# A change to a kernel

A Trainium2 kernel in raw Bass for eight cores. Each change is traced through the code before it is run; then its result is given, and at the end why.

## The inputs

From the reference program:

~~~python
D_MODEL = 1024
BATCH = 4
SEQ = 4096
DEPTH = 2
GRID_W = 64
CTX_LEN = 256
POOL_WIDTH = 512
POOL_GROUPS = 4
POOL_GROUP_DIM = POOL_WIDTH // POOL_GROUPS
POOL_WINDOWS = (2, 4, 8, 16)
N_HEADS = 8
N_KV_HEADS = 2
HEAD_DIM = 64
Q_GROUP = N_HEADS // N_KV_HEADS
ATTN_WIDTH = N_HEADS * HEAD_DIM
KV_WIDTH = N_KV_HEADS * HEAD_DIM
MIX_WIDTH = POOL_WIDTH + ATTN_WIDTH
PROJ_WIDTH = POOL_WIDTH + ATTN_WIDTH + 2 * KV_WIDTH
WINDOW = 128
BLOCK = 128
ROPE_BASE = 10000.0
ROPE_AXIS_DIM = HEAD_DIM // 2
D_FF = 2816
N_MOD = 9
EPS = 1e-6
NEG_INF = -1e30
def setup_inputs(seed: int = 0) -> dict:
    key = jax.random.key(seed)
    ks = jax.random.split(key, 24)
    f32 = jnp.float32
    nrm = lambda k, shape, s: jax.random.normal(k, shape, f32) * s
    gain = lambda k, shape: 1.0 + 0.1 * jax.random.normal(k, shape, f32)
    return {
        "x": nrm(ks[0], (BATCH, SEQ, D_MODEL), 1.0),
        "c": nrm(ks[1], (BATCH, D_MODEL), 1.0),
        "ctx": nrm(ks[2], (BATCH, CTX_LEN, D_MODEL), 1.0),
        "c_ctx": nrm(ks[3], (D_MODEL,), 1.0),
        "w_mod": nrm(ks[4], (DEPTH, D_MODEL, N_MOD * D_MODEL), D_MODEL ** -0.5),
        "b_mod": nrm(ks[5], (DEPTH, N_MOD * D_MODEL), 0.02),
        "norm_ffn1": gain(ks[6], (DEPTH, D_MODEL)),
        "w_ffn1_in": nrm(ks[7], (DEPTH, D_MODEL, 2 * D_FF), D_MODEL ** -0.5),
        "w_ffn1_out": nrm(ks[8], (DEPTH, D_FF, D_MODEL), D_FF ** -0.5),
        "norm_mix": gain(ks[9], (DEPTH, D_MODEL)),
        "w_in": nrm(ks[10], (DEPTH, D_MODEL, PROJ_WIDTH), D_MODEL ** -0.5),
        "w_pool": nrm(ks[11], (DEPTH, POOL_GROUPS, POOL_GROUP_DIM, POOL_GROUP_DIM), POOL_GROUP_DIM ** -0.5),
        "pool_scale": gain(ks[12], (DEPTH, POOL_WIDTH)),
        "sink": nrm(ks[13], (DEPTH, N_HEADS), 1.0),
        "w_out": nrm(ks[14], (DEPTH, MIX_WIDTH, D_MODEL), MIX_WIDTH ** -0.5),
        "norm_ffn2": gain(ks[15], (DEPTH, D_MODEL)),
        "w_ffn2_in": nrm(ks[16], (DEPTH, D_MODEL, 2 * D_FF), D_MODEL ** -0.5),
        "w_ffn2_out": nrm(ks[17], (DEPTH, D_FF, D_MODEL), D_FF ** -0.5),
        "norm_final": gain(ks[18], (D_MODEL,)),
    }
~~~

## The kernel

This version passes the check below. Parts that the changes do not touch are left out, as marked.

~~~python
import numpy as np
from contextlib import ExitStack
import concourse.bass as bass
import concourse.mybir as mybir
from concourse.bass_utils import run_bass_kernel_spmd
F32 = mybir.dt.float32
BF16 = mybir.dt.bfloat16
AF = mybir.ActivationFunctionType
ALU = mybir.AluOpType
D = 1024
DFF = 2816
NJ = DFF // 128
# ... lines 13 to 15 left out
NCOL = 2560
CTX = 256
WCOLS = 512 + 128 + 256 + 512
EPS = 1e-6
DEPTH = 2
# ... lines 21 to 31 left out
    def view(self, off, dtype, shape):
        esz = 4 if dtype == F32 else 2
        n = int(np.prod(shape))
        assert off % 4 == 0 and off + n * esz <= self.nbytes, (off, n, esz, self.nbytes)
        ap = self.t[:, off // 4: off // 4 + (n * esz + 3) // 4]
        if dtype != F32:
            ap = ap.bitcast(dtype)
        if len(shape) == 2:
            ap = ap.rearrange("p (a b) -> p a b", a=shape[0])
        elif len(shape) == 3:
            ap = ap.rearrange("p (a b c) -> p a b c", a=shape[0], b=shape[1])
        return ap
def subtiles(n, step=512):
    out, off = [], 0
    while off < n:
        m = min(step, n - off)
        out.append((off, m))
        off += m
    return out
class Step:
    def __init__(self, kind):
        self.kind = kind
class Signal:
    def __init__(self, handle):
        self.sem, self.count = handle, 0
    def tick(self, by=1):
        self.count += by
        return self.sem, self.count
# ... lines 60 to 64 left out
    def lacks(self, ev):
        if ev is None or self.least.get(ev[0].name, 0) >= ev[1]:
            return False
        self.least[ev[0].name] = ev[1]
        return True
def build():
    nc = bass.Bass("TRN2", target_bir_lowering=False)
    es = ExitStack()
    with es:
# ... lines 74 to 83 left out
        win = din("win", [DEPTH, 128, 8, WCOLS])
        wout = din("wout", [DEPTH, 128, 8, D])
        wpoolT = din("wpoolT", [DEPTH, 128, 4, 128])
        pscale = din("pscale", [DEPTH, 128, 4])
# ... lines 88 to 93 left out
        A = Arena(nc, es, 212480, "arena")
        pos = [0]
        def alloc(dtype, shape, dma=False):
            esz = 4 if dtype == F32 else 2
            nb = int(np.prod(shape)) * esz
            al = 512 if dma else 64
            pos[0] = (pos[0] + al - 1) // al * al
            v = A.view(pos[0], dtype, shape)
            pos[0] += (nb + al - 1) // al * al
            return v
        hT = alloc(F32, [8, NCOL], dma=True)
# ... lines 105 to 109 left out
        ones = alloc(BF16, [128])
        sc = alloc(BF16, [8, 2])
        modraw_l = [alloc(F32, [72, 2]) for _ in range(2)]
# ... lines 113 to 119 stand in the diff
        rstd = alloc(F32, [512])
        pos[0] = (pos[0] + 511) // 512 * 512
        PH2 = pos[0]
        nTb = alloc(BF16, [8, 1280], dma=True)
# ... lines 124 to 132 left out
        pos[0] = PH2
        nTt = [alloc(BF16, [8, 256]) for _ in range(2)]
        cst = [alloc(F32, [2, 256]) for _ in range(2)]
        rt = [alloc(F32, [256]) for _ in range(2)]
        band = alloc(BF16, [4, 552])
# ... lines 138 to 159 stand in the diff
        mask_s = alloc(BF16, [2, 128])
        sinkl = alloc(BF16, [192])
        assert pos[0] <= A.nbytes, pos[0]
        ps = [es.enter_context(nc.psum_tensor("ps%d" % i, [128, 512], F32)) for i in range(8)]
        PA, PB, PY, PSS, PM = (0, 1), (2, 3), (4, 5), 6, 7
        SBANKS, PVBANKS, FILL = (0, 1, 2), (3, 4), (5, 6, 7)
        signals = {}
        def signal(name):
            signals[name] = Signal(es.enter_context(nc.semaphore(name)))
            return signals[name]
# ... lines 170 to 174 left out
        wm_in = [signal("wm_in%d" % s) for s in range(NWM)]
        out_sent = [signal("out_sent%d" % k) for k in range(8)]
# ... lines 177 to 183 stand in the diff
        mask_in, sinkl_in, band_in, win_in = [signal(s) for s in ("mask_in", "sinkl_in", "band_in", "win_in")]
        woup_in, wou_in, wpl_in, psc_in = [signal(s) for s in ("woup_in", "wou_in", "wpl_in", "psc_in")]
        esink_set, vones_set, wpl_scaled, fuse_mm, fused = [
# ... lines 187 to 193 stand in the diff
        plan = []
        def step(kind):
            st = Step(kind)
            plan.append(st)
            return st
        turn = {}
        def next_of(name, n):
            turn[name] = turn.get(name, -1) + 1
            return turn[name] % n
        emptied = [None] * 8
        h_final = {}
        def h_when(k, c0, n):
            when = [h_final[k, b] for b in range(c0 // 128, (c0 + n + 127) // 128) if (k, b) in h_final]
            if when:
                return max(when, key=lambda ev: ev[1])
            return (x_in[k].sem, 16) if c0 + n <= 512 else (x1_in.sem, 16) if c0 + n <= 1024 else (x2_in.sem, 16) if c0 + n <= 1280 else (x3_in.sem, 16)
        def run(fs):
            for f in fs:
                f()
# ... lines 213 to 277 left out
        sq_free, tmp_free = [None] * 2, [None] * 2
        norm_at = {"acc": None, "sumb": None, "rstd": None}
        nT_free = {}
        def square_step(k, c0, n, where=0):
            st = step("square")
            st.k, st.c0, st.n, st.where = k, c0, n, where
            st.h = h_when(k, c0, n)
            if k == 0:
                st.slot_free = norm_at["acc"]
                st.squared = squared.tick()
                return None
            st.slot = next_of("sq", 2)
            st.slot_free = sq_free[st.slot]
            st.squared = squared.tick()
            st.sumb_free = norm_at["sumb"] if k == 7 else None
# ... lines 293 to 298 stand in the diff
            st.bank_free = emptied[bank]
            norm_at["sumb"] = st.summed = summed.tick()
# ... lines 301 to 312 stand in the diff
                st.rstd, st.mod = tile["rstd"], scaled_at[k] if (l, i) == (0, 0) else scaled_ready[l, i]
                st.slot = next_of("tmp", 2)
# ... lines 315 to 341 stand in the diff
            added = resid_added.tick(len(st.parts))
            emptied[st.bank] = added
# ... lines 344 to 347 left out
        def seg_tiles(l, i, c0, sn):
            return [norm_tile(l, i, c0 + off, n, ("nT", off), lambda: PSS) for (off, n) in subtiles(sn)]
# ... lines 350 to 356 left out
        def ffn(l, f, i, segs, begin={}, after=(), extra=(), in_extra=(), then=None, skew=2):
# ... lines 358 to 365 left out
            for si, (c0, sn) in enumerate(segs):
                sts = subtiles(sn)
                lastseg = si + 1 == len(segs)
                side = list(in_extra) if lastseg else []
                planned = {}
                def load_ahead():
                    for j in range(NJ):
                        if (l, f, si, j) not in slot_of:
                            if j >= NAB and planned.get(j - NAB, 0) < len(sts):
                                return
                            load_ab_of(l, f, si, j)
                def ffn_in(j, off, n):
# ... lines 378 to 384 stand in the diff
                    st.sa_free, st.g_free = sa_free[st.p], g_free.get(off)
                    emptied[PA[st.p]] = st.silu = silu_done.tick()
# ... lines 387 to 440 left out
        utok_free, utok_at, k_at, v_at, q_at = [None] * 6, {}, {}, {}, {}
# ... lines 442 to 448 left out
        def mix_norm(l, h):
            c0, n = half_cols(h, l)
            return norm_tile(l, 1, c0, n, ("nTt%d" % (h % 2), 0), fill_bank)
# ... lines 452 to 458 stand in the diff
            load_cs(l, 0)
# ... lines 460 to 465 stand in the diff
            st.b, st.cs_free = h % 2, cs_free[h % 2]
            cs_at[h] = cs_in[h % 2].tick(16)
# ... lines 468 to 474 stand in the diff
            emptied[st.bank] = v_at[h] = v_set.tick()
# ... lines 476 to 486 left out
        def proj_u(l, h, tb):
            c0, n = half_cols(h, l)
            st = step("proj_u")
            st.b, st.tb, st.blk = h % 2, tb, c0 // 128 + tb
# ... lines 491 to 497 stand in the diff
            st = step("proj_q")
# ... lines 499 to 504 left out
        def pool(l, h, p, nb):
# ... lines 506 to 510 left out
            else:
                st.srcs = [(j0, 144, 0, 0, 136) if h == 1 else (j0, 0, 8, 0, 136)]
                if h > 1:
                    st.srcs.append((j0 - 1, 0, 136, 0, 8))
# ... lines 515 to 521 stand in the diff
            for s in st.srcs:
                utok_free[s[0] % 6] = st.full
# ... lines 524 to 611 left out
        def mix_out(l, h, d, n, half):
            st = step("mix_out")
            st.l, st.i, st.d, st.n, st.c0, st.b = l, 1, d, n, 256 * h, h % 2
            st.loaded, st.fused = mx["load"].wou, mx["fused"]
            st.bank = fill_bank()
# ... lines 617 to 650 stand in the diff
            def kv(h):
# ... lines 652 to 661 left out
            fuses = [(0.43, lambda g=g: fuse(l, g)) for g in range(4)]
            scales = [(0.0, pool_weights)]
# ... lines 664 to 670 left out
            end = 8 if last else 9
            halves = {}
# ... lines 673 to 696 stand in the diff
            nT_free["nT"] = (nT_free["nTt0"][0], nT_free["nTt1"][0], mx["pool_last"], cs_free[0], cs_free[1], rt_free[0])
            ab_free[:] = [mx["pool_last"]] * NAB
# ... lines 699 to 703 left out
        def final_tile(c0, n):
            tile = {}
            def square(k):
                tile["added"] = square_step(k, c0, n)
# ... lines 708 to 714 left out
                tile["rstd"] = rms_step(n, tile["added"], PSS)
            def scale(k, eng="dve"):
                st = step("final")
                st.k, st.c0, st.n, st.rstd, st.gain, st.eng, st.where = k, c0, n, tile["rstd"], tile["gain", k], eng, 0
# ... lines 719 to 722 left out
            tile["square"] = [lambda k=k: square(k) for k in range(8)]
            tile["rms"] = rms
            tile["scale"] = [lambda k=k: scale(k) for k in range(8)]
            return tile
        def final_last(tiles):
            state = {}
            def on_row(d, c0, n):
                w = tiles.index((c0, n))
                state["added", w] = square_step(d, c0, n, w)
# ... lines 732 to 737 stand in the diff
                for w, (c0, n) in enumerate(tiles):
# ... lines 739 to 745 stand in the diff
        def x_later(tile, after):
            st = step("x_later")
            st.tile, st.after = tile, after
            (x1_in, x2_in, x3_in)[tile].tick(16)
# ... lines 750 to 785 stand in the diff
            e.wait_ge(consts_set.sem, 1)
            e.wait_ge(silu_c.sem, 1)
            for st in plan:
# ... lines 789 to 798 left out
                elif st.kind == "mod_first":
                    if waited.lacks(st.loaded):
                        e.wait_ge(*st.loaded)
                    if waited.lacks(st.bank_free):
                        e.wait_ge(*st.bank_free)
                    for m in range(2):
                        for k in range(8):
# ... lines 806 to 812 stand in the diff
                        e.wait_ge(*st.added)
                    e.matmul(ps[st.bank][:, 0:st.n], ones, (sumb, sumb2)[st.where][:, 0:st.n],
                             start=True, stop=True).then_inc(summed.sem, 1)
# ... lines 816 to 823 stand in the diff
                        mm = e.matmul(ps[PA[st.p]][:, 0:st.n], wab_s[st.slot][:, 0, k, :],
# ... lines 825 to 832 left out
                elif st.kind == "ffn_out":
# ... lines 834 to 837 left out
                    if waited.lacks(st.bank_free):
                        e.wait_ge(*st.bank_free)
# ... lines 840 to 842 left out
                    mm.then_inc(out_full.sem, 1)
# ... lines 844 to 851 stand in the diff
                        for k in range(8):
# ... lines 853 to 869 left out
                elif st.kind == "proj_q":
                    if waited.lacks(st.bank_free):
                        e.wait_ge(*st.bank_free)
# ... lines 873 to 875 left out
                    mm.then_inc(q_full.sem, 1)
# ... lines 877 to 884 stand in the diff
                        g = 2 * st.p + gi
# ... lines 886 to 893 left out
                elif st.kind == "fuse":
                    if waited.lacks(st.loads.woup):
                        e.wait_ge(*st.loads.woup)
                    if waited.lacks(st.scaled):
                        e.wait_ge(*st.scaled)
# ... lines 899 to 905 stand in the diff
                        e.wait_ge(*st.q)
                    if waited.lacks(st.k):
                        e.wait_ge(*st.k)
                    if waited.lacks(st.bank_free):
                        e.wait_ge(*st.bank_free)
# ... lines 911 to 944 left out
        def scalar_program(e):
            waited = Waited()
            e.wait_ge(c_in.sem, 16)
# ... lines 948 to 954 stand in the diff
                    op = e.activation(to[:, 0:st.n], hT[:, st.k, st.c0:st.c0 + st.n],
                                      AF.Square).then_inc(squared.sem, 1)
                    if waited.lacks(st.h):
                        op._wait_ge(*st.h)
                elif st.kind == "rms":
                    r = (rstd, tmp_s[0])[st.where][:, 0:st.n]
                    if waited.lacks(st.rstd_free):
                        e.wait_ge(*st.rstd_free)
                    op = e.activation(r, ps[st.bank][:, 0:st.n], AF.Ln, bias=epsb[:, 0:1],
                                      scale=1.0 / D).then_inc(logged.sem, 1)
                    if waited.lacks(st.summed):
                        op._wait_ge(*st.summed)
# ... lines 967 to 973 stand in the diff
                        if waited.lacks(ev):
                            e.wait_ge(*ev)
                    to, off = {"nT": nTb, "nTt0": nTt[0], "nTt1": nTt[1]}[st.dst[0]], st.dst[1]
                    op = e.activation(to[:, st.k, off + st.off:off + st.off + st.n], tmp_s[st.slot][:, 0:st.n], AF.Identity,
                                      bias=modraw_l[st.l][:, 24 * st.i + st.k, st.s:st.s + 1],
                                      scale=Amod_l[st.l][:, st.i, st.k, st.s:st.s + 1]).then_inc(normed.sem, 1)
# ... lines 980 to 994 left out
                elif st.kind == "proj_v":
                    if waited.lacks(st.vones):
                        e.wait_ge(*st.vones)
# ... lines 998 to 1003 stand in the diff
                    if waited.lacks(st.pt_free):
                        e.wait_ge(*st.pt_free)
                    op = e.activation(PT[st.pt], ps[st.bank][:, :], AF.Exp, scale=0.125).then_inc(exped.sem, 1)
                    if waited.lacks(st.full):
                        op._wait_ge(*st.full)
# ... lines 1009 to 1023 left out
        def vector_program(e):
# ... lines 1025 to 1028 left out
            for st in plan:
# ... lines 1030 to 1058 left out
                elif st.kind == "mod_gate":
                    if waited.lacks(st.added):
                        e.wait_ge(*st.added)
                    e.tensor_scalar(gate_l[st.l][:, st.i], modraw_l[st.l][:, (3 * st.i + 2) * 8:(3 * st.i + 3) * 8, :],
                                    0.5 if st.i != 1 else 1.0, None, ALU.mult).then_inc(mod_set.sem, 1)
                elif st.kind == "scale":
                    if waited.lacks(st.rstd):
                        e.wait_ge(*st.rstd)
                    op = e.tensor_tensor(tmp_s[st.slot][:, 0:st.n], hT[:, st.k, st.a:st.a + st.n],
# ... lines 1068 to 1073 stand in the diff
                    if waited.lacks(st.g_free):
                        e.wait_ge(*st.g_free)
                    op = e.tensor_tensor(gTb[:, st.j, st.off:st.off + st.n], sa_s[st.p][:, 0:st.n], ps[PB[st.p]][:, 0:st.n],
                                         ALU.mult).then_inc(gated.sem, 1)
# ... lines 1078 to 1093 left out
                elif st.kind == "pool_weights":
                    if waited.lacks(st.loads.wpl):
                        e.wait_ge(*st.loads.wpl)
# ... lines 1097 to 1104 stand in the diff
                    for hf in range(2):
                        e.tensor_copy(wou[:, st.g, hf * 512:(hf + 1) * 512], ps[st.banks[hf]][:, :]).then_inc(fused.sem, 1)
                elif st.kind == "proj_k":
# ... lines 1108 to 1113 left out
                    if waited.lacks(st.full):
                        op._wait_ge(*st.full)
                    for (to, fr) in ((0, 64), (64, 0)):
                        e.tensor_tensor(rt[1][to:to + 64, 0:n], ps[st.bank][fr:fr + 64, 0:n], cs[to:to + 64, 1, 0:n],
                                        ALU.mult).then_inc(roped.sem, 1)
                    op = e.tensor_tensor(kT[:, st.g, st.c0:st.c0 + n], rt[0][:, 0:n], rt[1][:, 0:n],
# ... lines 1120 to 1126 stand in the diff
                    if waited.lacks(st.full):
                        op._wait_ge(*st.full)
# ... lines 1129 to 1142 left out
                elif st.kind == "pool":
                    if waited.lacks(st.out_free):
                        e.wait_ge(*st.out_free)
                    op = e.tensor_copy(mixcat[st.h % 2][:, 2 * st.p:2 * st.p + 2, 0:st.n],
                                       ps[st.bank][:, :].rearrange("p (g n) -> p g n", g=2)[:, :, 0:st.n]
# ... lines 1148 to 1161 stand in the diff
                        e.wait_ge(*st.full)
                    if waited.lacks(st.out_free):
# ... lines 1164 to 1177 left out
        def gpsimd_program(e):
            waited = Waited()
            for st in plan:
# ... lines 1181 to 1199 left out
                elif st.kind == "square" and st.k > 0:
                    total = (acc, tmp_s[1])[st.where]
# ... lines 1202 to 1208 left out
                    if waited.lacks(st.squared):
                        op._wait_ge(*st.squared)
                elif st.kind == "mix_enter":
                    if waited.lacks(st.read):
                        e.wait_ge(*st.read)
                    if waited.lacks(st.gated):
# ... lines 1215 to 1229 stand in the diff
                        e.wait_ge(*st.rstd)
                    if waited.lacks(st.gain):
                        e.wait_ge(*st.gain)
                    e.tensor_tensor(hT[:, st.k, st.c0:st.c0 + st.n], hT[:, st.k, st.c0:st.c0 + st.n], r[:, 0:st.n],
                                    ALU.mult).then_inc(fin_pool.sem, 1)
        def sync_program(e):
            waited = Waited()
            e.dma_start(out=cTs, in_=cT).then_inc(c_in.sem, 16)
            for st in plan:
# ... lines 1239 to 1246 left out
                elif st.kind == "x_later":
                    if waited.lacks(st.after):
                        e.wait_ge(*st.after)
                    a, b = ((512, 1024), (1024, 1280), (1280, 2560))[st.tile]
                    e.dma_start(out=hT[:, :, a:b], in_=xT[:, :, a:b]).then_inc((x1_in, x2_in, x3_in)[st.tile].sem, 16)
# ... lines 1252 to 1259 stand in the diff
                    e.dma_start(out=cst[st.b][:, :, 0:st.n], in_=csT[:, :, st.c0:st.c0 + st.n]).then_inc(cs_in[st.b].sem, 16)
# ... lines 1261 to 1302 left out
        wins.append(_kmajor(np.concatenate([u, v, kk, q], axis=1)))
# ... lines 1304 to 1318 left out
def _band(out_pos, src_pos, offs, lo, hi):
    P = np.asarray(out_pos)[None, :]
    Q = np.asarray(src_pos)[:, None]
    offs = np.asarray(offs)
    win = P[None, :, :] + offs[:, None, None]
# ... lines 1324 to 1369 left out
    for core in range(8):
# ... lines 1371 to 1375 left out
    for core in range(8):
# ... lines 1377 to 1381 left out
~~~

## The check

Each version is built for the chip and then run in the instruction-level simulator with its race detector on. The run must end, and the outputs must be finite and agree with the reference within bounds. A version can fail by a data race, a semaphore race, a deadlock, NaN or inf, wrong values, a read of memory that it has not written, or a refusal by the build. The simulator fills memory that was never written with NaN and refuses most reads of bytes that still belong to an earlier tile. The race detector takes semaphore waits and drains, with what follows from them, as order. Queue order serves between TensorE's matmuls and transposes, except in the row-tile case below; on another engine it does not order a compute instruction's write after an earlier compute instruction's read, whatever the distance. It also counts as data races, when nothing orders them, two engines on one PSUM bank and 32-partition quadrant, reads included; two matmuls from different row tiles of one tiling mode into one bank and quadrant; and two Pool instructions in which different Q7 cores both read or both write the same 16 partitions, the cores being counted from each operand's start partition. A wait on an engine's compute instruction covers its earlier compute instructions. Most reads of SBUF or PSUM bytes last written under another tensor's name are refused, padding included.

## Change 1, to the kernel above

~~~diff
--- before.py
+++ after.py
@@ -113,7 +113,9 @@
         Amod_l = [alloc(F32, [3, 8, 2]) for _ in range(2)]
         gate_l = [alloc(F32, [3, 8, 2]) for _ in range(2)]
         epsb = alloc(F32, [2])
+        SQ = pos[0]
         sqf = [alloc(F32, [512]) for _ in range(2)]
+        sqb = [A.view(SQ + 1024 * i, BF16, [512]) for i in range(4)]
         acc = alloc(F32, [512])
         sumb = alloc(BF16, [512])
         tmp_s = [alloc(F32, [512]) for _ in range(2)]
@@ -138,22 +140,19 @@
         assert pos[0] <= PH2 + 20480
         pos[0] = PH2 + 20480
         wou = alloc(BF16, [8, D])
+        KT = pos[0]
         kT = alloc(BF16, [2, NCOL])
         Vx = alloc(BF16, [20, 192])
         utok = [alloc(BF16, [512]) for _ in range(6)]
         qT = [alloc(BF16, [8, 256]) for _ in range(2)]
         NPT = 8
         PT = [alloc(BF16, [512]) for _ in range(NPT)]
-        MIXCAT = pos[0]
         mixcat = [alloc(BF16, [8, 256]) for _ in range(2)]
         rcp = alloc(F32, [512])
         assert pos[0] <= PH2 + 88064
-        wplT_h, wplTs_h, psc_h = [], [], []
-        for h in range(2):
-            pos[0] = MIXCAT + 4096 * h
-            wplT_h.append(alloc(F32, [4, 128]))
-            wplTs_h.append(alloc(BF16, [4, 128]))
-            psc_h.append(alloc(F32, [4]))
+        wplT_s = A.view(KT + 2 * 1536, F32, [4, 128])
+        wplTs_s = A.view(KT + 2 * (NCOL + 1536), BF16, [4, 128])
+        psc_s = A.view(KT + 2 * (NCOL + 2048), F32, [4])
         pos[0] = PH2 + 88064
         w_in = alloc(BF16, [8, WCOLS])
         esink = alloc(BF16, [2, 512])
@@ -177,7 +176,7 @@
         vec_in, c_in, sinkf_in, consts_set, silu_c = [signal(s) for s in ("vec_in", "c_in", "sinkf_in", "consts_set", "silu_c")]
         mod_mm, mod_added, mod_set = signal("mod_mm"), signal("mod_added"), signal("mod_set")
         squared, sq_added, summed, logged, rstd_set = [signal(s) for s in ("squared", "sq_added", "summed", "logged", "rstd_set")]
-        times, normed = signal("times"), signal("normed")
+        times, normed, normed_dve = signal("times"), signal("normed"), signal("normed_dve")
         a_full, b_full, silu_done, gated = signal("a_full"), signal("b_full"), signal("silu_done"), signal("gated")
         out_full, resid_added = signal("out_full"), signal("resid_added")
         gain_times, fin_dve, fin_pool = signal("gain_times"), signal("fin_dve"), signal("fin_pool")
@@ -187,7 +186,7 @@
             signal(s) for s in ("esink_set", "vones_set", "wpl_scaled", "fuse_mm", "fused")]
         cs_in = [signal("cs_in0"), signal("cs_in1")]
         v_full, k_full, u_full, q_full = [signal(s) for s in ("v_full", "k_full", "u_full", "q_full")]
-        v_set, roped, k_set, u_set, q_set = [signal(s) for s in ("v_set", "roped", "k_set", "u_set", "q_set")]
+        v_set, roped, k_set, u_set, u_act, q_set = [signal(s) for s in ("v_set", "roped", "k_set", "u_set", "u_act", "q_set")]
         band_full, pooled = signal("band_full"), signal("pooled")
         score_full, exped, masked, pv_mm, pv_logged, recip_set, att_set = [
             signal(s) for s in ("score_full", "exped", "masked", "pv_mm", "pv_logged", "recip_set", "att_set")]
@@ -293,6 +292,25 @@
             st.sum_set = sq_added.now() if k > 1 else None
             sq_free[st.slot] = norm_at["acc"] = sq_added.tick()
             return norm_at["acc"]
+        sqb_free = [None] * 4
+        def sum_step(k, n, slot, ev):
+            st = step("sum")
+            st.k, st.n, st.slot, st.squared = k, n, slot, ev
+            st.bank_free = emptied[PSS] if k == 0 else None
+            sqb_free[slot] = sq_free[0] = sq_free[1] = summed.tick()
+            return sqb_free[slot]
+        def square_only(k, c0, n):
+            st = step("square_only")
+            st.k, st.c0, st.n, st.h = k, c0, n, h_when(k, c0, n)
+            st.slot = next_of("sqb", 4)
+            st.slot_free = [ev for ev in (sqb_free[st.slot], norm_at["acc"]) if ev]
+            return st.slot, squared.tick()
+        def rms_only(n, full):
+            st = step("rms")
+            st.n, st.added, st.bank, st.where, st.summed = n, None, PSS, 0, full
+            st.rstd_free = norm_at["rstd"]
+            st.logged = emptied[PSS] = logged.tick()
+            return rstd_set.tick()
         def rms_step(n, added, bank, where=0):
             st = step("rms")
             st.n, st.added, st.bank, st.where = n, added, bank, where
@@ -301,12 +319,22 @@
             st.rstd_free = norm_at["rstd"]
             st.logged = emptied[bank] = logged.tick()
             return rstd_set.tick()
-        def norm_tile(l, i, c0, n, dst, bank):
-            tile = {}
+        def norm_tile(l, i, c0, n, dst, bank, on_pe=False, split=False):
+            tile, ready = {}, []
             def square(k):
-                tile["added"] = square_step(k, c0, n)
+                if not on_pe:
+                    tile["added"] = square_step(k, c0, n)
+                    return
+                ready.append((k, n, *square_only(k, c0, n)))
+                if k >= 3:
+                    sum_step(*ready.pop(0))
             def rms():
-                tile["rstd"] = rms_step(n, tile["added"], bank())
+                if not on_pe:
+                    tile["rstd"] = rms_step(n, tile["added"], bank())
+                    return
+                while ready:
+                    tile["sum"] = sum_step(*ready.pop(0))
+                tile["rstd"] = rms_only(n, tile["sum"])
             def scale(k, a, m, s):
                 st = step("scale")
                 st.l, st.i, st.k, st.a, st.n, st.s, st.off = l, i, k, a, m, s, a - c0
@@ -315,27 +343,32 @@
                 st.slot_free = tmp_free[st.slot]
                 st.times = norm_at["rstd"] = times.tick()
                 st.dst, st.dst_free = dst, nT_free.get(dst[0], ())
-                tmp_free[st.slot] = normed_at[dst] = normed.tick()
+                st.eng = "dve" if split and k % 2 else "act"
+                tmp_free[st.slot] = (normed_dve if st.eng == "dve" else normed).tick()
+                normed_at.setdefault(dst, {})[st.eng] = tmp_free[st.slot]
             tile["square"] = [lambda k=k: square(k) for k in range(8)]
             tile["rms"] = rms
             tile["scale"] = [lambda k=k, a=a, m=m, s=s: scale(k, a, m, s)
                              for k in range(8) for (a, m, s) in colset_ranges(c0, n)]
             return tile
         normed_at = {}
-        def chain(tiles):
-            out = []
+        def chain(tiles, lag=2):
+            return sum(chain_parts(tiles, lag), [])
+        def chain_parts(tiles, lag=2):
+            parts = []
             for t in range(len(tiles) + 1):
-                sq = list(tiles[t]["square"]) if t < len(tiles) else [nothing, nothing]
-                out += sq[:2]
-                rest = sq[2:]
+                out = []
+                sq = list(tiles[t]["square"]) if t < len(tiles) else [nothing] * lag
+                out += sq[:lag] if t else sq
+                rest = sq[lag:] if t else []
                 if t:
                     out.append(tiles[t - 1]["rms"])
                     for f in tiles[t - 1]["scale"]:
                         out.append(f)
                         if rest:
                             out.append(rest.pop(0))
-                out += rest
-            return out
+                parts.append(out + rest)
+            return parts
         def resid(st, c0, n):
             st.parts = colset_ranges(c0, n)
             st.gate = gate_ready[st.l, st.i]
@@ -378,7 +411,7 @@
                     st = step("ffn_in")
                     st.off, st.n, st.j = off, n, j
                     st.slot, st.loaded = slot_of[l, f, si, j]
-                    st.ready = normed_at["nT", off]
+                    st.ready = list(normed_at["nT", off].values())
                     st.p = next_of("p", 2)
                     st.a_free, st.b_free = emptied[PA[st.p]], emptied[PB[st.p]]
                     st.a_full, st.b_full = a_full.tick(), b_full.tick()
@@ -452,7 +485,7 @@
         def mix_enter(l):
             st = step("mix_enter")
             st.l, st.read, st.gated, st.modded = l, b_full.now(), gated.now(), mod_mm.now()
-            st.masks, st.sinkl, st.band, st.win = mask_in.tick(16), sinkl_in.tick(16), band_in.tick(16), win_in.tick(16)
+            st.masks, st.sinkl, st.band = mask_in.tick(16), sinkl_in.tick(16), band_in.tick(16)
             st.esink = esink_set.tick(2)
             nT_free["nTt0"] = nT_free["nTt1"] = (st.read,)
             cs_free[0] = cs_free[1] = st.read
@@ -460,6 +493,14 @@
             load_cs(l, 1)
             mx["enter"] = st
         mx = {}
+        def load_win(l, part):
+            st = step("load_win")
+            st.l, st.part, mx["win"] = l, part, win_in.tick(16)
+        def enter_steps(l):
+            side = [lambda: mix_enter(l)] + chain([mix_norm(l, 0), mix_norm(l, 1)])
+            for part in range(4):
+                side.insert(1 + 8 * part, lambda part=part: load_win(l, part))
+            return side
         def load_cs(l, h):
             st = step("load_cs")
             st.c0, st.n = half_cols(h, l)
@@ -468,7 +509,7 @@
         def proj_v(l, h):
             c0, n = half_cols(h, l)
             st = step("proj_v")
-            st.h, st.b, st.blk, st.nb, st.ready, st.win = h, h % 2, c0 // 128, n // 128, normed_at["nTt%d" % (h % 2), 0], mx["enter"].win
+            st.h, st.b, st.blk, st.nb, st.ready, st.win = h, h % 2, c0 // 128, n // 128, list(normed_at["nTt%d" % (h % 2), 0].values()), mx["win"]
             st.bank = fill_bank()
             st.bank_free, st.vones = emptied[st.bank], mx["load"].vones
             st.full = v_full.tick()
@@ -491,7 +532,8 @@
             st.bank = fill_bank()
             st.bank_free, st.utok_free = emptied[st.bank], utok_free[st.blk % 6]
             st.full = u_full.tick()
-            emptied[st.bank] = utok_at[st.blk] = u_set.tick()
+            st.eng = "act" if h <= 1 else "dve"
+            emptied[st.bank] = utok_at[st.blk] = (u_act if st.eng == "act" else u_set).tick()
             nT_free["nTt%d" % (h % 2)] = (st.full,)
         def proj_q(l, h, c):
             c0, n = half_cols(h, l)
@@ -515,7 +557,7 @@
                 st.srcs.append((j0 + 1, 0, 0, 120, 136))
                 if nb == 2:
                     st.srcs.append((j0 + 2, 0, 0, 248, 8))
-            st.u = max((utok_at[s[0]] for s in st.srcs), key=lambda ev: ev[1])
+            st.u = [utok_at[s[0]] for s in st.srcs]
             st.bank = fill_bank()
             st.bank_free, st.out_free = emptied[st.bank], mixcat_free[h % 2]
             st.full = band_full.tick()
@@ -617,34 +659,38 @@
             st.bank_free, st.att, st.pooled = emptied[st.bank], half["att"], mx["pooled", h]
             st.full = mixcat_free[h % 2] = out_full.tick()
             resid(st, 256 * h, n)
-        def weave(units, fill, side, side_from=0.0):
+        def weave(units, fill, side, side_from=0.0, side_to=0.88, units_to=1.0):
             total = sum(c for c, _ in fill) or 1.0
             done, fi, si = 0.0, 0, 0
             n = max(len(units), 1)
             for ui in range(n):
                 if units:
                     unit(*units[ui])
-                while fi < len(fill) and done + 0.5 * fill[fi][0] <= total * (ui + 1) / n:
+                while fi < len(fill) and done + 0.5 * fill[fi][0] <= total * units_to * (ui + 1) / n:
                     done += fill[fi][0]
                     fill[fi][1]()
                     fi += 1
-                    share = (done / total - side_from) / (1.0 - side_from)
+                    share = (done / total - side_from) / (side_to - side_from)
                     while not units and si < len(side) and si < share * len(side):
                         side[si]()
                         si += 1
-                share = ((ui + 1) / n - side_from) / (1.0 - side_from)
+                share = (units_to * (ui + 1) / n - side_from) / (side_to - side_from)
                 while units and si < len(side) and si < share * len(side):
                     side[si]()
                     si += 1
             for c, f in fill[fi:]:
                 f()
+                done += c
+                share = (done / total - side_from) / (side_to - side_from)
+                while si < len(side) and si < share * len(side):
+                    side[si]()
+                    si += 1
             run(side[si:])
         def mix(l, nxt):
             last = l == DEPTH - 1
             first = 1 if last else 0
             st = step("mix_load")
             st.l, st.out_read = l, out_full.now()
-            st.tb = 1 - first
             st.woup, st.wou = woup_in.tick(16), wou_in.tick(16)
             st.wpl, st.psc, st.vones = wpl_in.tick(16), psc_in.tick(16), vones_set.tick()
             mx["load"] = st
@@ -673,24 +719,29 @@
             for h in range(first, end + 1):
                 halves[h], items = items_of(l, h)
                 units = [(l, it, kb, mask) for (it, kb, mask) in items]
-                side, fill, side_from = [], [], 0.0
+                side, fill, side_from, side_to, units_to = [], [], 0.0, 0.88, 1.0
                 if h < 9:
                     fill += kv(h + 1) + (qs(h + 1) if h + 1 <= end else []) + us(h + 1)
                 if h == end - 1 and not last:
                     fill += pools(h) + outs(h - 1, halves[h - 1]) + pools(h + 1)
                 elif h == end:
                     fill += (pools(h) if last else []) + [(0.0, lambda: mix_leave(l))] + outs(h - 1, halves[h - 1])
-                    side, side_from = nxt(), 0.35 if last else 0.05
+                    side, side_from, side_to, units_to = nxt(), 0.35 if last else 0.05, 1.0, 0.75 if last else 0.6
                 else:
                     if h > first:
                         fill += outs(h - 1, halves[h - 1])
                     fill += pools(h)
-                if h == first:
-                    fill += ([] if last else scales) + fuses
+                if h == first and not last:
+                    fill += scales
+                if h == 1:
+                    at = 4
+                    for f in fuses:
+                        fill.insert(at, f)
+                        at += 2
                 if h + 2 <= 9:
                     load_cs(l, h + 2)
                     side = chain([mix_norm(l, h + 2)])
-                weave(units, fill, side, side_from)
+                weave(units, fill, side, side_from, side_to, units_to)
             run([f for _, f in outs(end, halves[end])])
             wo_free[:] = [out_full.now()] * NWO
         def mix_leave(l):
@@ -732,6 +783,8 @@
                 st = step("gain")
                 st.k, st.c0, st.n, st.squared = d, c0, n, squared.now()
                 state["gain", w, d] = gain_times.tick()
+                if d == 7 and w == 0:
+                    step("warm")
             def finish():
                 for w, (c0, n) in enumerate(tiles):
                     state["rstd", w] = rms_step(n, state["added", w], (PSS, PM)[w], w)
@@ -739,7 +792,7 @@
                     for k in range(8):
                         st = step("final")
                         st.k, st.c0, st.n, st.rstd, st.gain, st.where = k, c0, n, state["rstd", w], state["gain", w, k], w
-                        st.eng = "pool" if k % 3 == 2 else "dve"
+                        st.eng = "dve"
                         st.scaled = (fin_dve if st.eng == "dve" else fin_pool).tick()
                         out_sent[k].tick(16)
             return on_row, finish
@@ -750,36 +803,41 @@
         step("opening")
         for j in range(3):
             load_ab_of(0, 0, 0, j)
-        first, second, third = [norm_tile(0, 0, c0, n, ("nT", c0), lambda: PSS) for (c0, n) in subtiles(1280)]
+        first, second, third = [norm_tile(0, 0, c0, n, ("nT", c0), None, on_pe=True, split=True)
+                                for (c0, n) in subtiles(1280)]
         run(first["square"])
         for c in range(8):
             mod_first(c)
-            if c == 5:
+            if c == 2:
                 x_later(0, wm0_in[c].now())
+                first["rms"]()
+            if c == 6:
                 x_later(1, wm0_in[c].now())
-                first["rms"]()
-            if c >= 5:
-                run(first["scale"][2 * (c - 5 if c < 7 else 2):2 * (c - 4 if c < 7 else 8)])
-        later = chain([second, third])
+            if c >= 2:
+                run(first["scale"][2 * (c - 2 if c < 7 else 5):2 * (c - 1 if c < 7 else 8)])
+        later = chain_parts([second, third])
         mods0 = mod_steps(0, [2, 4, 3, 5, 7, 6, 8])
         run([mod_fetch] * 3)
         mods0.insert(9, lambda: x_later(2, b_full.now()))
         ffn(0, 0, 0, [(0, 1280), (1280, 1280)], extra=mods0,
-            begin={0: later[:10], 2: later[10:25], 5: later[25:]}, skew=3,
-            after=[lambda: mix_enter(0)] + chain([mix_norm(0, 0), mix_norm(0, 1)]))
+            begin={1: later[0], 2: later[1], 5: later[2]}, skew=3,
+            after=enter_steps(0))
         mods1 = [mod_steps(1, [1, 0, 2]), mod_steps(1, [4, 3, 5, 7, 6, 8])]
-        mix(0, lambda: chain(seg_tiles(0, 2, 0, 1280)))
-        ffn(0, 1, 2, [(0, 1280), (1280, 1152)], extra=mods1[0], then=(1, 0),
+        parts = chain_parts(seg_tiles(0, 2, 0, 1280), 5)
+        mix(0, lambda: parts[0] + parts[1])
+        ffn(0, 1, 2, [(0, 1280), (1280, 1152)], extra=mods1[0], then=(1, 0), skew=3,
+            begin={0: parts[2][:12], 1: parts[2][12:], 3: parts[3][:9], 4: parts[3][9:]},
             after=chain(seg_tiles(1, 0, 0, 1280)))
         ffn(1, 0, 0, [(0, 1280), (1280, 1152)], extra=mods1[1],
-            after=[lambda: mix_enter(1)] + chain([mix_norm(1, 0), mix_norm(1, 1)]))
-        mix(1, lambda: chain(seg_tiles(1, 2, 256, 1024)))
+            after=enter_steps(1))
+        parts1 = chain_parts(seg_tiles(1, 2, 256, 1024), 5)
+        mix(1, lambda: parts1[0] + parts1[1])
         on_row, finish = final_last([(1280, 512), (1792, 512)])
         def watch():
             on_out[0] = on_row
         def fin_first():
             return chain([final_tile(256, 512), final_tile(768, 512)])
-        ffn(1, 1, 2, [(256, 1024), (1280, 1024)], in_extra=fin_first() + [watch])
+        ffn(1, 1, 2, [(256, 1024), (1280, 1024)], skew=3, begin={0: parts1[2][:9], 1: parts1[2][9:]}, in_extra=fin_first() + [watch])
         finish()
         def tensor_program(e):
             waited = Waited()
@@ -806,7 +864,14 @@
                             mm = e.matmul(ps[st.bank][:, 2 * m:2 * m + 2], wm0_s[st.c][:, m, k, :],
                                           sc[:, k, :], start=(k == 0), stop=(k == 7))
                     mm.then_inc(mod_mm.sem, 1)
-                elif st.kind == "rms":
+                elif st.kind == "sum":
+                    if waited.lacks(st.bank_free):
+                        e.wait_ge(*st.bank_free)
+                    if waited.lacks(st.squared):
+                        e.wait_ge(*st.squared)
+                    e.matmul(ps[PSS][:, 0:st.n], ones, sqb[st.slot][:, 0:st.n],
+                             start=(st.k == 0), stop=(st.k == 7)).then_inc(summed.sem, 1)
+                elif st.kind == "rms" and st.added:
                     if waited.lacks(st.bank_free):
                         e.wait_ge(*st.bank_free)
                     if waited.lacks(st.added):
@@ -816,8 +881,9 @@
                 elif st.kind == "ffn_in":
                     if waited.lacks(st.loaded):
                         e.wait_ge(*st.loaded)
-                    if waited.lacks(st.ready):
-                        e.wait_ge(*st.ready)
+                    for ev in st.ready:
+                        if waited.lacks(ev):
+                            e.wait_ge(*ev)
                     if waited.lacks(st.a_free):
                         e.wait_ge(*st.a_free)
                     for k in range(8):
@@ -844,8 +910,9 @@
                 elif st.kind == "proj_v":
                     if waited.lacks(st.win):
                         e.wait_ge(*st.win)
-                    if waited.lacks(st.ready):
-                        e.wait_ge(*st.ready)
+                    for ev in st.ready:
+                        if waited.lacks(ev):
+                            e.wait_ge(*ev)
                     if waited.lacks(st.bank_free):
                         e.wait_ge(*st.bank_free)
                     for tb in range(st.nb):
@@ -877,8 +944,9 @@
                 elif st.kind == "pool":
                     if waited.lacks(st.band):
                         e.wait_ge(*st.band)
-                    if waited.lacks(st.u):
-                        e.wait_ge(*st.u)
+                    for ev in st.u:
+                        if waited.lacks(ev):
+                            e.wait_ge(*ev)
                     if waited.lacks(st.bank_free):
                         e.wait_ge(*st.bank_free)
                     for gi in range(2):
@@ -899,7 +967,7 @@
                     for hf in range(2):
                         if waited.lacks(st.free[hf]):
                             e.wait_ge(*st.free[hf])
-                        e.matmul(ps[st.banks[hf]][:, :], wplTs_h[st.loads.tb][:, st.g, :],
+                        e.matmul(ps[st.banks[hf]][:, :], wplTs_s[:, st.g, :],
                                  wou[:, st.g, hf * 512:(hf + 1) * 512], start=True, stop=True).then_inc(fuse_mm.sem, 1)
                 elif st.kind == "score":
                     if waited.lacks(st.q):
@@ -948,7 +1016,17 @@
             e.activation(sc, cTs, AF.Silu).then_inc(silu_c.sem, 1)
             e.wait_ge(consts_set.sem, 2)
             for st in plan:
-                if st.kind == "square":
+                if st.kind == "square_only":
+                    for ev in st.slot_free:
+                        if waited.lacks(ev):
+                            e.wait_ge(*ev)
+                    op = e.activation(sqb[st.slot][:, 0:st.n], hT[:, st.k, st.c0:st.c0 + st.n],
+                                      AF.Square).then_inc(squared.sem, 1)
+                    if waited.lacks(st.h):
+                        op._wait_ge(*st.h)
+                elif st.kind == "warm":
+                    e.activation(epsb[:, 1:2], epsb[:, 0:1], AF.Ln)
+                elif st.kind == "square":
                     if waited.lacks(st.slot_free):
                         e.wait_ge(*st.slot_free)
                     to = (acc, tmp_s[1])[st.where] if st.k == 0 else sqf[st.slot]
@@ -967,7 +1045,7 @@
                     op = e.activation(r, r, AF.Exp, scale=-0.5).then_inc(rstd_set.sem, 1)
                     if waited.lacks(st.logged):
                         op._wait_ge(*st.logged)
-                elif st.kind == "scale":
+                elif st.kind == "scale" and st.eng == "act":
                     if waited.lacks(st.mod):
                         e.wait_ge(*st.mod)
                     for ev in st.dst_free:
@@ -998,6 +1076,12 @@
                     op = e.copy(Vx[:, st.blk:st.blk + st.nb, :].rearrange("p b (x d) -> p b x d", x=3)[:, :, 0::2, :],
                                 ps[st.bank][:, 0:128 * st.nb].rearrange("p (b g d) -> p b g d", b=st.nb, g=2)
                                 ).then_inc(v_set.sem, 1)
+                    if waited.lacks(st.full):
+                        op._wait_ge(*st.full)
+                elif st.kind == "proj_u" and st.eng == "act":
+                    if waited.lacks(st.utok_free):
+                        e.wait_ge(*st.utok_free)
+                    op = e.copy(utok[st.blk % 6], ps[st.bank][:, :]).then_inc(u_act.sem, 1)
                     if waited.lacks(st.full):
                         op._wait_ge(*st.full)
                 elif st.kind == "score":
@@ -1068,6 +1152,19 @@
                                          rstd[:, st.off:st.off + st.n], ALU.mult).then_inc(times.sem, 1)
                     if waited.lacks(st.slot_free):
                         op._wait_ge(*st.slot_free)
+                    if st.eng == "dve":
+                        if waited.lacks(st.mod):
+                            e.wait_ge(*st.mod)
+                        for ev in st.dst_free:
+                            if waited.lacks(ev):
+                                e.wait_ge(*ev)
+                        if waited.lacks(st.times):
+                            e.wait_ge(*st.times)
+                        off = st.dst[1] + st.off
+                        e.tensor_scalar(nTb[:, st.k, off:off + st.n], tmp_s[st.slot][:, 0:st.n],
+                                        Amod_l[st.l][:, st.i, st.k, st.s:st.s + 1],
+                                        modraw_l[st.l][:, 24 * st.i + st.k, st.s:st.s + 1],
+                                        ALU.mult, ALU.add).then_inc(normed_dve.sem, 1)
                 elif st.kind == "ffn_in":
                     if waited.lacks(st.b_full):
                         e.wait_ge(*st.b_full)
@@ -1097,8 +1194,8 @@
                     if waited.lacks(st.loads.psc):
                         e.wait_ge(*st.loads.psc)
                     for g in range(4):
-                        e.tensor_scalar(wplTs_h[st.loads.tb][:, g, :], wplT_h[st.loads.tb][:, g, :],
-                                        psc_h[st.loads.tb][:, g:g + 1], None, ALU.mult).then_inc(wpl_scaled.sem, 1)
+                        e.tensor_scalar(wplTs_s[:, g, :], wplT_s[:, g, :],
+                                        psc_s[:, g:g + 1], None, ALU.mult).then_inc(wpl_scaled.sem, 1)
                 elif st.kind == "fuse":
                     if waited.lacks(st.full):
                         e.wait_ge(*st.full)
@@ -1120,7 +1217,7 @@
                                          ALU.add).then_inc(k_set.sem, 1)
                     if waited.lacks(st.roped):
                         op._wait_ge(*st.roped)
-                elif st.kind == "proj_u":
+                elif st.kind == "proj_u" and st.eng == "dve":
                     if waited.lacks(st.utok_free):
                         e.wait_ge(*st.utok_free)
                     op = e.tensor_copy(utok[st.blk % 6], ps[st.bank][:, :]).then_inc(u_set.sem, 1)
@@ -1148,14 +1245,6 @@
                                        ).then_inc(pooled.sem, 1)
                     if waited.lacks(st.full):
                         op._wait_ge(*st.full)
-                elif st.kind == "cover":
-                    if waited.lacks(st.masks):
-                        e.wait_ge(*st.masks)
-                    p = PT[st.pt].rearrange("p (h q) -> p h q", h=4)
-                    op = e.tensor_tensor(p, p, mask_s[:, st.mask, :].unsqueeze(1).broadcast_to([128, 4, 128]),
-                                         ALU.mult).then_inc(masked.sem, 1)
-                    if waited.lacks(st.exped):
-                        op._wait_ge(*st.exped)
                 elif st.kind == "attend":
                     rows, den = slice(64 * st.g, 64 * st.g + 64), slice(64 - 64 * st.g, 128 - 64 * st.g)
                     if waited.lacks(st.full):
@@ -1215,15 +1304,25 @@
                         e.wait_ge(*st.gated)
                     if waited.lacks(st.modded):
                         e.wait_ge(*st.modded)
-                    e.dma_start(out=w_in, in_=win[st.l]).then_inc(win_in.sem, 16)
                     e.dma_start(out=mask_s, in_=cmask).then_inc(mask_in.sem, 16)
                     e.dma_start(out=sinkl[0:1, :], in_=sinkl_in_).then_inc(sinkl_in.sem, 16)
                     e.dma_start(out=band, in_=bandT).then_inc(band_in.sem, 16)
+                elif st.kind == "load_win":
+                    ks = slice(2 * st.part, 2 * st.part + 2)
+                    e.dma_start(out=w_in[:, ks, :], in_=win[st.l, :, ks, :]).then_inc(win_in.sem, 16)
                 elif st.kind == "mix_load":
                     if waited.lacks(st.out_read):
                         e.wait_ge(*st.out_read)
                     e.dma_start(out=wou[:, 0:4, :], in_=wout[st.l, :, 0:4, :]).then_inc(woup_in.sem, 16)
                     e.dma_start(out=wou[:, 4:8, :], in_=wout[st.l, :, 4:8, :]).then_inc(wou_in.sem, 16)
+                elif st.kind == "cover":
+                    if waited.lacks(st.masks):
+                        e.wait_ge(*st.masks)
+                    p = PT[st.pt].rearrange("p (h q) -> p h q", h=4)
+                    op = e.tensor_tensor(p, p, mask_s[:, st.mask, :].unsqueeze(1).broadcast_to([128, 4, 128]),
+                                         ALU.mult).then_inc(masked.sem, 1)
+                    if waited.lacks(st.exped):
+                        op._wait_ge(*st.exped)
                 elif st.kind == "final" and st.eng == "pool":
                     r = (rstd, tmp_s[0])[st.where]
                     if waited.lacks(st.rstd):
@@ -1252,8 +1351,8 @@
                 elif st.kind == "mix_load":
                     if waited.lacks(st.out_read):
                         e.wait_ge(*st.out_read)
-                    e.dma_start(out=wplT_h[st.tb], in_=wpoolT[st.l]).then_inc(wpl_in.sem, 16)
-                    e.dma_start(out=psc_h[st.tb], in_=pscale[st.l]).then_inc(psc_in.sem, 16)
+                    e.dma_start(out=wplT_s, in_=wpoolT[st.l]).then_inc(wpl_in.sem, 16)
+                    e.dma_start(out=psc_s, in_=pscale[st.l]).then_inc(psc_in.sem, 16)
                 elif st.kind == "load_cs":
                     if waited.lacks(st.cs_free):
                         e.wait_ge(*st.cs_free)
~~~

### Trace

1. The hunks in order.
- `sqb`: four BF16 [512] views over the two `sqf` slots. `wplT_s`, `wplTs_s` and `psc_s` move from mixcat into kT.
- New signals `normed_dve` and `u_act`.
- `sum_step`, `square_only` and `rms_only`: the first norms sum on TensorE in bank PSS=6.
- `norm_tile` gains `on_pe` and `split`; `normed_at` becomes a dict per engine; `chain_parts`.
- `load_win` in four parts on `win_in`; `enter_steps`.
- `proj_u` on ACT for h<=1; pool waits a list.
- `weave` bounds; fuses move to h==1; `scales` stays in h==first and only for l=0.
- "warm" on ACT; finals all on DVE; new openings and skews.
- `cover` moves from DVE to Pool.

2. sqb extent. `sqf` is two F32 [512], 2048 bytes each, 64-aligned, so 4096 bytes from SQ. `sqb` slot i sits at SQ+1024i with 1024 bytes, ending at 4096, exactly covered. Slots 0 and 1 overlie sqf[0]; 2 and 3 overlie sqf[1]. All are views of one arena tensor, so no name changes.

3. Slot reuse, first tile. `square(k)` appends and sums once k>=3, so k=3 issues the sum of k=0. Slots for k=0..3 are 0..3. At k=4 slot 0 has `sqb_free[0]` from the sum of k=0, issued at k=3. Closed. The `square_only` ACT write waits on `st.slot_free`. The sum waits on `st.squared`, and matmul k has start only for k=0, stop for k=7. Between first's k=0 and k=7 no other matmul may hit bank 6. The opening runs all first squares (sums 0..4), then mod_first(0..2), then `rms`, which drains sums 5, 6, 7. Does mod_first use bank 6? Its `st.bank` is in left-out lines. A start there would clear bank 6 bits only if in bank 6; the printed lines do not show that.

4. Second and third in chain. parts[0] = second's 8 squares, with `if t else sq` taking the whole list. parts[1] = third sq[:2], rms of second, scales interleaved with third's rest. Third's sums begin at its k=3, after second's rms, whose `while ready` drains. Is `ready` shared across tiles? It is made per `norm_tile`, so no. Third's k=0 sum takes `emptied[PSS]`, set by second's `logged` tick. The rms matmul branch is skipped because `st.added` is None. The slot free for third k=0: next_of continues 0, and `sqb_free[0]` is second's k=4. Good.

5. Does `rms_only` reach ACT properly? ACT reads `ps[st.bank]` with `st.summed = full`, `st.rstd_free`, `st.where`=0. `st.logged` is set. `norm_at["sumb"]` is left unset; sumb is not written. Later square_step uses `sq_free` = summed event, a later sqf write waits for the last sum. Last sum covers earlier TensorE ones. `st.slot_free` in the ordinary square branch waits sq_free before writing sqf. Pool's "square" reads only kind "square", so square_only is ignored. Closed.

6. Shared `squared` semaphore: increments all on ACT in plan order, counts monotone. `summed`: all TensorE. `normed` only ACT, `normed_dve` only DVE, `u_set` DVE, `u_act` ACT. Do `fin` counts agree? `st.eng = "dve"` and `fin_dve.tick()` together. Fine.

7. The split scale on DVE. `tensor_tensor` writes tmp_s[slot], ticks `times`, then `waited.lacks(st.times)` waits for it, then `tensor_scalar` with mult, add and two F32 [P,1] pointers of the same dtype, legal. It writes nTb only; split is used only by dst "nT". tmp reuse: `tmp_free[slot]` is the normed_dve event; DVE waits it by `op._wait_ge(*st.slot_free)`. With 8 k over `colset_ranges`, slots alternate and the event carries either semaphore. `normed_at` holds the last event per engine, and a list goes to ffn_in. On a later tile, `setdefault` keeps an old "dve" event, which is older and satisfied: harmless. tmp_s[0]/[1] are also used by `where`=1 of the final, at the end; `tmp_s` use there waits through left-out or unchanged lines.

8. `st.mod` for (0,0) is `scaled_at[k]`, per k. The opening runs scales 0,1 at c=2 through c=6, then 10..15 at c=7 (first tile may yield 16 entries if a range splits in two). At c=2, list index 0:2. If colset_ranges gives one range for (0,512) there are 8 scales; k=0,1 at c=2; k=2,3 at c=3; k=4,5 at c=4; k=6,7 at c=5. `scaled_at[k]` must exist when scale(k) is planned. The old slicing reached index 16, which fits tile (0,512) splitting in two colsets at `CTX` = 256, so there are 16 entries, two per k. The count of 8 above is corrected: c=2 runs k=0, c=6 runs k=4, c=7 runs 10:16, k=5..7, so k<=c throughout.

9. Weights in kT. kT rows are 2560 BF16. `wplT_s` covers g=0, columns 1536 to 2559 (2048 bytes, exact). `wplTs_s` covers g=1, columns 1536 to 2047; `psc_s` is 16 bytes from column 2048. KT is PH2+36864, so these bytes lie near PH2+39936 to 46096, inside the same FFN region as `wou`. Their DMA waits `out_read`, the same event that guards the wou load. kT columns from 1536 are first written by half 6, whose kv is filled at h=5; fuses are at h=1. Is that later DVE write ordered after the PE read? DVE's fuse copy waits `st.full` of the fuse matmuls, which waited `wpl_scaled`. That chain orders both the wplTs read and DVE's own wplT and psc reads.

10. Fuses versus `mix_out`. At l=0, h=1 fuses go to indices 4, 6, 8, 10, so the last falls after seven original items. kv(2), qs(2) and us(2) come before outs(0). Their exact lengths are left out; v, two k's, four q's and two u's would be nine. At l=1, h=1 is first, so no outs precede.

11. `load_win`. The four inserts at 1, 9, 17, 25 follow `mix_enter` on Pool, whose waits on `st.read` and `st.gated` precede them in that queue. Semaphore totals are 64, then 128; proj_v waits the full total. No partial waiter exists.

12. `cover` on Pool. PT and mask_s are SBUF, so the GPSIMD ban on PSUM in the skill's PSUM page is not met. It keeps both waits, masks and exped. `masked` now comes from Pool alone. ACT rewrites PT only after `pt_free`. The next mask DMA waits `b_full`, which follows PV matmuls that waited `masked`.

13. `proj_u` on ACT: bank and utok events become `u_act`; the pool waits each source event rather than a max across semaphores. A later DVE write of the slot waits `utok_free`, the pool's `band_full`, which followed u_act. Gelled with step 6, no count mixes engines.

14. Lag 5. parts[1] runs five squares of the next tile before rms. sumb is rewritten only at k=7, in `rest`, after rms is planned, so `norm_at["sumb"]` is current. begin keys 0,1 precede tile 1 at skew 3, and 3,4 precede tile 2, if keys are rounds (left out). At h=end `mix_leave` costs 0 and precedes the first scale, index 14 of the side list, in both layers. `warm` writes epsb column 1, which no printed line reads, after `consts_set`.

15. Weighing. No fault is established. The riskiest accesses are the scaled pool weights inside kT, closed by DVE's wait on the fuse matmuls, and the open accumulation in bank 6, closed by `emptied[PSS]` and per-tile draining. Left-out planner lines keep some risk. The forecast is a pass.

Verdict before the run: it passes the check (chance of passing: 77 in 100).

### Result

The version failed with a data race.

~~~text
RaceCondition: Single-core race (core 0)
WRITE(arena) without proper synchronization with prior op READ(arena) which is PE instruction #190, but this WRITE is only synchronized with PE instructions through #181.
Prior Instruction I-269 :  PE Matmult out=[dt.float32@ps6_set:[[512, 128], [1, 512]]] in=[dt.bfloat16@arena_set+43200:[[106240, 128], [1, 512]], dt.bfloat16@arena_set+41536:[[106240, 128], [1, 128]]] start_tensor_calc=False stop_tensor_calc=False tile_size=(128, 128) tile_position=(0, 0)  update:S[summed]++1
Current Instruction I-19208 : ACT Activation out=[dt.bfloat16@arena_set+43200:[[106240, 128], [1, 256]]] in=[dt.float32@arena_set+3584:[[53120, 128], [1, 256]], 0, 1, 0] func=ActivationFunctionType.Square  update:S[squared]++1
~~~

## Trying a fix

The current instruction, ACT I-19208, squares 256 columns at hT offset 3584 = 2560 + 1024: k=1 of `third`. Its `sqb` slot is 17 % 4 = 1. The prior one, PE #190, reads that slot with neither start nor stop: the sum of `second`'s k=5 (13 % 4 = 1). PE is covered only through #181.

`square` sums three squares late, so `second`'s k=7 plans sum 4, and sums 5, 6, 7 wait for `rms`. `chain_parts` puts `sq[:lag]`, with `lag=2`, before that `rms`. At `third`'s k=1, `sqb_free[1]` therefore still names the sum of `second`'s k=1. Step 4 checked only k=0.

A repair can plan sum 5 before slot 1 is reused. Lag 1 does so and keeps the late sums; `first` has its own `rms` before `second`'s squares, and the other chains use `square_step`.

~~~diff
--- before.py
+++ after.py
@@ -816,5 +816,5 @@
             if c >= 2:
                 run(first["scale"][2 * (c - 2 if c < 7 else 5):2 * (c - 1 if c < 7 else 8)])
-        later = chain_parts([second, third])
+        later = chain_parts([second, third], 1)
         mods0 = mod_steps(0, [2, 4, 3, 5, 7, 6, 8])
         run([mod_fetch] * 3)
~~~

With lag 1 only `third`'s k=0 precedes `second`'s `rms`; its slot 0 was released by sum 4, already planned. Squares k=1 and later follow the drained sums 5, 6, 7, so each takes a current event. `third`'s first sum still comes after the Ln tick on bank 6. No count or space changes, and plan order stays acyclic. The remaining risk is a second fault among the many other moves, some resting on left-out lines. Chance of passing: 77 in 100.

The patched version passed the check.

The pass bears out the slot-reuse cause and shows no second fault in this check; the patched version was not run on a chip. Lag 1 cures the fault by giving up one early square: `third`'s k=1 now follows `second`'s `rms`. The late sums and the TensorE norm stay. `chain_parts` still defaults to lag 2, so another caller with `on_pe` tiles would meet the same stale slot event.

## Why change 1 failed

The rule comes from the message and the code: a write on one engine must be ordered, by a wait or by what follows from waits, after another engine's earlier reads of its bytes. Before the change, `square_step` set `sq_free[st.slot]` in the same call that planned the square, so the next user of the slot always found a current event.

The Trainium skill's architecture overview says that engines run independently unless semaphores order them, so on a chip sum 5 could read the wrong squares; that was not run.

The trace in hindsight. Step 4 went wrong. It quoted the right placement, "parts[1] = third sq[:2], rms of second", then wrote "`sqb_free[0]` is second's k=4. Good." Only slot 0 was tested, not slot 1. Step 3 had already counted that the opening leaves sums 5, 6 and 7 to `rms`; the same count applied to the second tile shows the hole.

Step 4 also noted that third's sums begin after second's rms, which is true but says nothing of the squares that come before it. Step 5's "Closed" covers `sqf` reuse, not this. Step 15 named bank 6 draining as a main risk and passed over slot reuse. The trace named no second fault, and the patched version showed none in the check.

To carry over. When a change defers the reads of a rotating buffer, check for every slot that the read freeing it has been planned before the next writer looks up its free event, especially where the next tile's first writes are placed ahead of the previous tile's drain.
